# A change to a kernel

A Trainium2 kernel in Tile for eight cores. Each change is traced through the code before it is run; then its result is given, and at the end why.

## The inputs

From the reference program:

~~~python
D_MODEL = 2048
BATCH = 1
SEQ = 256
DEPTH = 1
HEAD_DIM = 128
MOBA_HEADS = 8
MOBA_BLOCK = 256
MOBA_TOPK = 3
DSA_HEADS = 8
IDX_HEADS = 16
IDX_DIM = 64
DSA_TOPK_MAX = 256
D_FF = 4 * D_MODEL
ROPE_THETA = 10000.0
Q_CHUNK = 32
RMS_EPS = 1e-6
MOBA_W = MOBA_HEADS * HEAD_DIM
DSA_W = DSA_HEADS * HEAD_DIM
IN_SIZES = (3 * MOBA_W, 3 * DSA_W, IDX_HEADS * IDX_DIM, IDX_DIM, IDX_HEADS, D_MODEL, D_MODEL)
D_IN = 3 * MOBA_W + 3 * DSA_W + IDX_HEADS * IDX_DIM + IDX_DIM + IDX_HEADS + 2 * D_MODEL
kernel_name = 'hybrid_moba_dsa_gated_block'
_drawn_inputs = setup_float32
def setup_float32(seed: int = 0) -> dict:
    key = jax.random.key(0)
    ks = jax.random.split(key, 16)
    f32 = jnp.float32
    def nrm(k, shape, fan_in, mult=1.0):
        return jax.random.normal(k, shape, f32) * (mult * fan_in ** -0.5)
    def gain(k):
        return 1.0 + 0.02 * jax.random.normal(k, (DEPTH, D_MODEL), f32)
    return {
        'x': jax.random.normal(ks[0], (BATCH, SEQ, D_MODEL), f32),
        'c': jax.random.normal(ks[1], (BATCH, D_MODEL), f32),
        'w_ada': nrm(ks[2], (DEPTH, D_MODEL, 6 * D_MODEL), D_MODEL),
        'b_ada': 0.02 * jax.random.normal(ks[3], (DEPTH, 6 * D_MODEL), f32),
        'g_pre_mix': gain(ks[4]),
        'g_post_mix': gain(ks[5]),
        'w_in': nrm(ks[6], (DEPTH, D_MODEL, D_IN), D_MODEL),
        'w_moba_out': nrm(ks[7], (DEPTH, MOBA_W, D_MODEL), MOBA_W),
        'w_dsa_out': nrm(ks[8], (DEPTH, DSA_W, D_MODEL), DSA_W),
        'w_o': nrm(ks[9], (DEPTH, D_MODEL, D_MODEL), D_MODEL),
        'g_pre_ffn': gain(ks[10]),
        'g_post_ffn': gain(ks[11]),
        'w_ff1': nrm(ks[12], (DEPTH, D_MODEL, D_FF), D_MODEL),
        'w_ff2': nrm(ks[13], (DEPTH, D_FF, D_MODEL), D_FF),
    }
def setup_float32(seed=0):
    import zlib
    import numpy as np
    out = dict(_drawn_inputs(seed))
    spreads = {}
    factors = {'g_post_mix': 5.017, 'g_pre_ffn': 19.365, 'g_post_ffn': 22.533}
    for name, (base, spread) in spreads.items():
        noise = np.random.default_rng([zlib.crc32(name.encode()), seed]).standard_normal(out[name].shape)
        drawn = base * np.exp(spread * noise) if base else spread * noise
        out[name] = __import__('jax').numpy.asarray(drawn.astype(out[name].dtype))
    for name, factor in factors.items():
        out[name] = (out[name] * factor).astype(out[name].dtype)
    return out
def setup_inputs():
    return {k: jnp.asarray(v).astype(jnp.bfloat16) for k, v in setup_float32(0).items()}
~~~

## The kernel

This version passes the check below.

~~~python
import numpy as np
import ml_dtypes
import concourse.bass as bass
from concourse import mybir
SH = ("core_a", "core_b", "hbm")
D = 2048
EPS = 1e-6
NEG = -1.0e30
def input_shard_spec():
    return {
        "w_ada": (None, SH, None),
        "c": (None, SH),
        "w_moba_out": (None, None, SH),
        "w_dsa_out": (None, None, SH),
        "w_o": (None, None, SH),
        "w_ff1": (None, None, SH),
        "w_ff2": (None, SH, None),
    }
def _tables():
    def rope(half):
        inv = np.power(10000.0, -np.arange(half, dtype=np.float32) / np.float32(half)).astype(np.float32)
        ang = np.arange(256, dtype=np.float32)[None, :] * inv[:, None]
        c, s = np.cos(ang), np.sin(ang)
        reps = 128 // half
        return np.tile(c, (reps, 1)), np.tile(s, (reps, 1))
    def perm(dim):
        half = dim // 2
        m = np.zeros((dim, dim), np.float32)
        for i in range(half):
            m[i + half, i] = -1.0
            m[i, i + half] = 1.0
        return m
    cm, sm = rope(64)
    ci, si = rope(32)
    p64 = perm(64)
    permI = np.zeros((128, 128), np.float32)
    permI[:64, :64] = p64
    permI[64:, 64:] = p64
    dupI = np.zeros((128, 128), np.float32)
    dupI[:64, :64] = np.eye(64)
    dupI[:64, 64:] = np.eye(64)
    dupP = np.zeros((128, 128), np.float32)
    dupP[:64, :64] = p64
    dupP[:64, 64:] = p64
    q = np.arange(128)
    t = np.stack([q, q + 128], 1)
    cb = np.where(np.arange(256)[None, None, :] <= t[:, :, None], 0.0, NEG).astype(np.float32)
    sel = np.zeros((128, 2, 32), np.float32)
    for p in range(128):
        for j in range(2):
            sel[p, j, j * 16 + p % 16] = 1.0
    blk = (q[:, None] // 8 == q[None, :] // 8).astype(np.float32) / D
    eye = np.eye(128, dtype=np.float32)
    rope_t = dict(ci=ci, si=si, cm=cm, sm=sm)
    mats = dict(permI=permI, dupI=dupI, dupP=dupP, sel=sel.reshape(128, 64), blk=blk, permM=perm(128),
                cb=cb.reshape(128, 512),
                cbp=cb.reshape(128, 2, 2, 8, 16).transpose(0, 1, 3, 2, 4).reshape(128, 512))
    selc = np.zeros((128, 8, 128), np.float32)
    for c in range(8):
        for p in range(128):
            selc[p, c, (p % 16) * 8 + c] = 1.0
    pidc = np.zeros((8, 128, 84), np.float32)
    for r in range(8):
        pidc[r, 64 + 2 * r, 0] = 1.0
        pidc[r, 64 + 2 * r + 1, 1] = 1.0
        pidc[r, :, 2] = 1.0 if r < 4 else 0.0
        for t16 in range(16):
            pidc[r, r * 16 + t16, 4 + t16] = 1.0
        own = np.concatenate([np.arange(16) + r * 16, np.arange(16) + r * 16 + 128])
        pidc[r, :, 20:52] = ci[:, own]
        pidc[r, :, 52:84] = si[:, own]
    return eye, rope_t, mats, selc.reshape(128, 1024), pidc
def _pack(d):
    off, cur, arrs = {}, 0, []
    for k, v in d.items():
        off[k] = (cur, v.shape[1])
        cur += v.shape[1]
        arrs.append(v)
    return off, np.concatenate(arrs, axis=1)
def kernel(tc, ins, outs):
    with tc.manual_schedule():
        _body(tc, ins, outs)
def _body(tc, ins, outs):
    nc = tc.nc
    f32, bf = mybir.dt.float32, mybir.dt.bfloat16
    A = mybir.ActivationFunctionType
    Op = mybir.AluOpType
    AX = mybir.AxisListType
    GROUP = [list(range(8))]
    sy, ac = nc.sync, nc.scalar
    V, S, G, PE = nc.vector, nc.scalar, nc.gpsimd, nc.tensor
    eye_np, rope_np, mats_np, selc_np, pidc_np = _tables()
    roff, rnp = _pack(rope_np)
    moff, mnp = _pack(mats_np)
    bfn = ml_dtypes.bfloat16
    eye_d = nc.inline_tensor(eye_np.astype(bfn), name="eye_c")
    rope_d = nc.inline_tensor(rnp, name="rope_c")
    mats_d = nc.inline_tensor(mnp.astype(bfn), name="mats_c")
    selc_d = nc.inline_tensor(selc_np.astype(bfn), name="selc_c")
    pidc_d = nc.inline_tensor(pidc_np, name="pidc_c")
    x = ins["x"][0]
    w_ada = ins["w_ada"][0]
    w_in = ins["w_in"][0]
    w_mo, w_do, w_o = ins["w_moba_out"][0], ins["w_dsa_out"][0], ins["w_o"][0]
    w_ff1, w_ff2 = ins["w_ff1"][0], ins["w_ff2"][0]
    out = outs[0][0]
    from contextlib import ExitStack
    with ExitStack() as es:
        P = es.enter_context(tc.sbuf_pool(name="persist", bufs=1))
        W = es.enter_context(tc.sbuf_pool(name="wreg", bufs=1))
        T = es.enter_context(tc.sbuf_pool(name="temp", bufs=2))
        PS = es.enter_context(tc.psum_pool(name="ps", bufs=8))
        def ps(name, shape=(128, 512), dt=f32):
            return PS.tile(list(shape), dt, name=name, tag="bank")
        def wt(name, shape, dt, kb):
            return W.tile(list(shape), dt, name=name, offset=int(kb * 1024))
        def t256(name, n=256):
            return T.tile([128, n], f32, name=name, tag="f256", bufs=8)
        def t512(name):
            return T.tile([128, 2, 256], f32, name=name, tag="f512", bufs=5)
        def pt(name, shape, dt=f32):
            return P.tile(list(shape), dt, name=name)
        def after(dma, inst):
            tc.add_manual_dep(dma.ins, inst.ins.name,
                              mybir.DependencyInfo(mybir.DependencyClass.Sync, mybir.DependencyReason.DATA),
                              reason="keeps the DMA queues short for an exchange")
            return dma
        m1r = pt("m1r", [128, 8, 32])
        m2r = [pt(f"m2r{i}", [128, 8, n]) for i, n in enumerate((32, 16, 16))]
        scr = pt("scr", [128, 2, 256])
        mkr = pt("mkr", [128, 2, 256], bf)
        yall = pt("yall", [128, 2, 8, 256], bf)
        zall = pt("zall", [128, 2, 8, 256], bf)
        oall = yall
        ssr = pt("ssr", [128, 8, 2])
        kall = pt("kall", [128, 8, 2, 32], bf)
        wall = pt("wall", [128, 8, 32])
        yL = pt("yL", [128, 2, 256], bf)
        r2r = pt("r2r", [128, 2])
        frv = zall[:].rearrange("p a r t -> p (a r t)").rearrange("p (c j n) -> p c j n", c=8, j=2)
        ofin = yall[:].rearrange("p a r t -> p (a r t)").rearrange("p (j r f) -> p j r f", j=2, r=8)
        shared = [m1r, *m2r, scr, mkr, yall, zall, ssr, yL, r2r, kall, wall[64:80]]
        warm = pt("warm", [128, 1])
        V.memset(warm[:], 1.0)
        def table(func):
            S.activation(warm[:], warm[:], func)
        eyeb = pt("eyeb", [128, 128], bf)
        vec1 = pt("vec1", [128, 128], bf)
        vec2 = pt("vec2", [34, 128], bf)
        pidc = pt("pidc", [128, 84])
        xnT = wt("xnT", [128, 16, 256], f32, 0)
        xt = wt("xt", [128, 2, 2048], bf, 16)
        wa1 = wt("wa1", [128, 2, 4096], bf, 24)
        wki = wt("wki", [128, 16, 80], bf, 40)
        wqi = wt("wqi", [128, 16, 128], bf, 42.5)
        wkh, wkl = wt("wkh", [128, 16, 80], bf, 46.5), wt("wkl", [128, 16, 80], bf, 49)
        wqh, wql = wt("wqh", [128, 16, 128], bf, 51.5), wt("wql", [128, 16, 128], bf, 55.5)
        wqkv = wt("wqkv", [128, 3, 16, 256], bf, 59.5)
        wg = wt("wg", [128, 2, 16, 256], bf, 83.5)
        for j in range(2):
            sy.dma_start(out=xt[:, j, :], in_=x[j * 128:(j + 1) * 128, :])
        ac.dma_start(out=eyeb[:], in_=eye_d[:, :])
        ac.dma_start(out=vec2[32:34, :], in_=ins["c"][0].rearrange("(n p) -> n p", p=128))
        ac.dma_start(out=vec1[0:96, :], in_=ins["b_ada"][0].rearrange("(n p) -> n p", p=128))
        ac.dma_start(out=vec1[96:112, :], in_=ins["g_pre_mix"][0].rearrange("(n p) -> n p", p=128))
        ac.dma_start(out=vec1[112:128, :], in_=ins["g_post_mix"][0].rearrange("(n p) -> n p", p=128))
        ac.dma_start(out=vec2[0:16, :], in_=ins["g_pre_ffn"][0].rearrange("(n p) -> n p", p=128))
        ac.dma_start(out=vec2[16:32, :], in_=ins["g_post_ffn"][0].rearrange("(n p) -> n p", p=128))
        table(A.Tanh)
        def kview(ap):
            return ap.rearrange("(k p) c -> p k c", p=128)
        def load_ada(dst, c0, n):
            r = []
            for kt in range(2):
                r.append(sy.dma_start(out=dst[:, kt], in_=w_ada[kt * 128:(kt + 1) * 128, c0:c0 + n]))
            return r
        for h in range(2):
            load_ada(wa1[:, :, h * 2048:(h + 1) * 2048], h * 2048, 2048)
        pid = sy.partition_id()
        sy.dma_start(out=pidc[:], in_=pidc_d[bass.ds(pid, 1), :, :].rearrange("o p c -> (o p) c"))
        sy.dma_start(out=wki[:], in_=kview(w_in[:, 7168:7248]))
        def load_wqi(hf):
            return sy.dma_start(out=wqi[:, hf * 8:(hf + 1) * 8],
                                in_=kview(w_in[hf * 1024:(hf + 1) * 1024, bass.ds(6144 + pid * 128, 128)]))
        load_wqi(0)
        cc = es.enter_context(
            tc.collective(replica_groups=GROUP, shared_outs=[s if isinstance(s, bass.AP) else s[:] for s in shared], sems=30)
        )
        sems = list(cc.sems)
        def gather(dst, src, pat, sem=None):
            s = sem if sem is not None else sems.pop(0)
            return s, cc.remote_dma_broadcast_einops(dst, src, remote_sem=s, repeat=pat)
        def a2a(dst, src, pat, sem=None):
            s = sem if sem is not None else sems.pop(0)
            return s, cc.remote_dma_broadcast_einops(dst, src, remote_sem=s, rearrange=pat)
        def rsq(ap):
            V.reciprocal(ap, ap)
            return S.activation(ap, ap, A.Sqrt)
        def sigmoid(dst, src, eng=None):
            S.activation(dst, src, A.Tanh, scale=0.5)
            (eng or V).tensor_scalar(dst, dst, 0.5, 0.5, Op.mult, Op.add)
        eyef = pt("eyef", [128, 128])
        G.tensor_copy(out=eyef[:], in_=eyeb[:])
        ones = pt("ones", [128, 128])
        G.memset(ones[:], 1.0)
        onesd = pt("onesd", [128, 1], bf)
        G.memset(onesd[:], 1.0)
        ones8 = pt("ones8", [8, 128])
        G.memset(ones8[:], 1.0 / D)
        pv = ps("pv", (128, 256), bf)
        PE.transpose(pv[:, 0:128], vec1[:], eyeb[:])
        PE.transpose(pv[:, 128:162], vec2[:], eyeb[0:34, 0:34])
        vec = pt("vec", [128, 162])
        V.tensor_copy(out=vec[:], in_=pv[:, 0:162])
        bada = vec[:, 0:96]
        g_pre, g_post = vec[:, 96:112], vec[:, 112:128]
        g2_pre, g2_post = vec[:, 128:144], vec[:, 144:160]
        ssq = pt("ssq", [128, 2])
        rx = pt("rx", [128, 2])
        dg = pt("dg", [128, 2, 128])
        sqj = wt("sqj", [128, 2048], bf, 46.5)
        S.activation(sqj[:], xt[:, 0, :], A.Square, accum_out=ssq[:, 0:1])
        th = pt("th", [128, 2])
        cs = pt("cs", [128, 2])
        csb = pt("csb", [128, 2, 2], bf)
        sigmoid(th[:], vec[:, 160:162])
        V.tensor_tensor(cs[:], th[:], vec[:, 160:162], Op.mult)
        V.tensor_copy(out=csb[:, :, 0], in_=cs[:])
        V.tensor_tensor(csb[:, :, 1], cs[:], csb[:, :, 0], Op.subtract)
        S.activation(sqj[:], xt[:, 1, :], A.Square, accum_out=ssq[:, 1:2])
        table(A.Sqrt)
        pxs = []
        xT = pt("xT", [128, 16, 256], bf)
        def xpose(g):
            px = ps("px", (128, 4, 256), bf)
            for i in range(4):
                kt = g * 4 + i
                for j in range(2):
                    PE.transpose(px[:, i, j * 128:(j + 1) * 128], xt[:, j, kt * 128:(kt + 1) * 128], eyeb[:])
            pxs.append(px)
        for g in range(4):
            xpose(g)
        def keep_clock(n):
            wm = ps("wm")
            for _ in range(n):
                PE.matmul(wm[:], lhsT=eyeb[:], rhs=xT[:, 0:2, :].rearrange("p a b -> p (a b)"), start=True, stop=True)
        V.tensor_scalar(rx[:], ssq[:], 1.0 / D, EPS, Op.mult, Op.add)
        rsq(rx[:])
        V.tensor_copy(out=xT[:, 0:4, :], in_=pxs[0][:])
        S.copy(out=xT[:, 4:8, :], in_=pxs[1][:])
        def ada_mm(pm, wa, n0, n1):
            for n in range(n0, n1):
                for kt in range(2):
                    PE.matmul(pm[:, n, :], lhsT=wa[:, kt, n * 128:(n + 1) * 128], rhs=csb[:, kt, :],
                              start=kt == 0, stop=kt == 1)
        def ada_red(pm, name):
            m = pt("m" + name, [128, 32])
            return m, V.tensor_reduce(m[:], pm[:], axis=AX.X, op=Op.add)
        def ada_gather(m, dst):
            s, inc = gather(dst[:], m[:], "R p f -> S p R f")
            cc.wait_inc(s, inc, acquire=[dst[:]])
        def ada_sum(src, b, name):
            mod = pt("mod" + name, [128, 32])
            V.tensor_reduce(mod[:], src[:].rearrange("p r n -> p n r"), axis=AX.X, op=Op.add)
            V.tensor_tensor(mod[:, 0:16], mod[:, 0:16], b[0], Op.add)
            V.tensor_tensor(mod[:, 16:32], mod[:, 16:32], b[1], Op.add)
            return mod
        pm1 = ps("pm1", (128, 32, 2))
        ada_mm(pm1, wa1, 0, 16)
        for j in range(2):
            V.tensor_scalar(dg[:, j, :], eyef[:], rx[:, j:j + 1], None, Op.mult)
        prb = ps("prb", (128, 288))
        PE.matmul(prb[:, 0:256], lhsT=ones[:], rhs=dg[:].rearrange("p a b -> p (a b)"), start=True, stop=True)
        rba = pt("rba", [128, 288])
        S.copy(out=rba[:, 0:256], in_=prb[:, 0:256])
        rb, rbo = rba[:, 0:256], rba[:, 256:288]
        rb4 = rb.rearrange("p (o t) -> p o t", o=1).broadcast_to((128, 4, 256))
        def make_xn(g, eng, src=None):
            eng.tensor_tensor(xnT[:, g * 4:g * 4 + 4, :], src[:, g * 4:g * 4 + 4, :] if src is not None else pxs[g][:], rb4, Op.mult)
        for g in (2, 3):
            S.copy(out=xT[:, g * 4:g * 4 + 4, :], in_=pxs[g][:])
        table(A.Exp)
        ada_mm(pm1, wa1, 16, 32)
        m1, m1_done = ada_red(pm1, "1")
        ada_gather(m1, m1r)
        sel16b = pt("sel16b", [128, 16], bf)
        V.tensor_copy(out=sel16b[:], in_=pidc[:, 4:20])
        dgo = pt("dgo", [128, 2, 16])
        for j in range(2):
            V.tensor_scalar(dgo[:, j, :], pidc[:, 4:20], rx[:, j:j + 1], None, Op.mult)
        make_xn(0, V)
        pxo = ps("pxo", (128, 16, 32))
        PE.matmul(prb[:, 256:288], lhsT=ones[:], rhs=dgo[:].rearrange("p a b -> p (a b)"), start=True, stop=True)
        for kt in range(16):
            for j in range(2):
                PE.matmul(pxo[:, kt, j * 16:(j + 1) * 16], lhsT=xt[:, j, kt * 128:(kt + 1) * 128], rhs=sel16b[:],
                          start=True, stop=True)
        V.tensor_copy(out=rbo, in_=prb[:, 256:288])
        kn = wt("kn", [128, 16, 32], f32, 46.5)
        for g in (2, 3):
            G.tensor_tensor(xnT[:, g * 4:g * 4 + 4, :], xT[:, g * 4:g * 4 + 4, :], rb4, Op.mult)
        after(load_wqi(1), m1_done)
        mats = pt("mats", [128, mnp.shape[1]], bf)
        ropet = pt("ropet", [128, rnp.shape[1]])
        sy.dma_start(out=mats[:], in_=mats_d[:, :])
        sy.dma_start(out=ropet[:, 0:512], in_=rope_d[:, 0:512])
        def Mb(k):
            o, n = moff[k]
            return mats[:, o:o + n]
        def Rt(k):
            o, n = roff[k]
            return ropet[:, o:o + n]
        base = sy.snap(pid * 256 + (pid >> 2) * 2048)
        def load_qkv(s):
            r = []
            for hf in range(2):
                r.append(sy.dma_start(out=wqkv[:, s, hf * 8:(hf + 1) * 8],
                                      in_=kview(w_in[hf * 1024:(hf + 1) * 1024, bass.ds(base + s * 1024, 256)])))
            return r
        load_qkv(0)
        load_qkv(1)
        def load_gate(s):
            r = []
            for hf in range(2):
                r.append(sy.dma_start(out=wg[:, s, hf * 8:(hf + 1) * 8],
                         in_=kview(w_in[hf * 1024:(hf + 1) * 1024, bass.ds(7248 + s * 2048 + pid * 256, 256)])))
            return r
        mod1 = ada_sum(m1r, (bada[:, 0:16], bada[:, 16:32]), "1")
        sh1 = mod1[:, 0:16]
        G1 = pt("G1", [128, 16])
        V.scalar_tensor_tensor(G1[:], mod1[:, 16:32], 1.0, g_pre, Op.add, Op.mult)
        sh1h = pt("sh1h", [128, 16, 2], bf)
        V.tensor_copy(out=sh1h[:, :, 0], in_=sh1)
        V.tensor_tensor(sh1h[:, :, 1], sh1, sh1h[:, :, 0], Op.subtract)
        def bc32(ap):
            return ap.rearrange("p (k o) -> p k o", o=1).broadcast_to((128, 16, 32))
        khh, khl = wt("khh", [128, 16, 32], bf, 48.5), wt("khl", [128, 16, 32], bf, 49.5)
        V.tensor_tensor(kn[:], pxo[:], rbo.rearrange("p (o t) -> p o t", o=1).broadcast_to((128, 16, 32)), Op.mult)
        V.tensor_tensor(kn[:], kn[:], bc32(G1[:]), Op.mult)
        V.tensor_tensor(kn[:], kn[:], bc32(sh1), Op.add)
        for kt in range(16):
            S.activation(wqh[:, kt, :], wqi[:, kt, :], A.Copy, scale=G1[:, kt:kt + 1])
            if kt == 4:
                S.copy(out=khh[:], in_=kn[:])
        G.tensor_tensor(khl[:], kn[:], khh[:], Op.subtract)
        for kt in range(16):
            V.scalar_tensor_tensor(wql[:, kt, :], wqi[:, kt, :], G1[:, kt:kt + 1], wqh[:, kt, :],
                                   Op.mult, Op.subtract)
        mf = pt("mf", [128, 3 * 128 + 64 + 128])
        G.tensor_copy(out=mf[:], in_=mats[:, 0:576])
        make_xn(1, G, xT)
        def Mf(k):
            o, n = moff[k]
            return mf[:, o:o + n]
        keep_clock(4)
        pbk = ps("pbk", (128, 2))
        for kt in range(16):
            PE.matmul(pbk[:], lhsT=wqi[:, kt, :], rhs=sh1h[:, kt, :], start=kt == 0, stop=kt == 15)
        pk = ps("pk", (128, 32))
        pq = ps("pq", (128, 256))
        def idx_q(part, k0, k1_):
            for kt in range(k0, k1_):
                PE.matmul(pq[:], lhsT=(wqh, wql)[part][:, kt, :], rhs=xT[:, kt, :],
                          start=part == 0 and kt == 0, stop=part == 1 and kt == 15)
        idx_q(0, 0, 8)
        for part, h_ in enumerate((khh, khl)):
            for kt in range(16):
                PE.matmul(pk[0:80, :], lhsT=wki[:, kt, :], rhs=h_[:, kt, :],
                          start=part == 0 and kt == 0, stop=part == 1 and kt == 15)
        idx_q(1, 0, 8)
        kf = pt("kf", [80, 32])
        S.copy(out=kf[:], in_=pk[0:80, :])
        s, inc = gather(wall[64:80], kf[64:80, :], "R p t -> S p R t")
        cc.wait_inc(s, inc, acquire=[wall[64:80]])
        pkd = ps("pkd", (128, 2, 32))
        PE.matmul(pkd[:, 0, :], lhsT=Mf("dupI")[0:64, :], rhs=kf[0:64, :], start=True, stop=True)
        PE.matmul(pkd[:, 1, :], lhsT=Mf("dupP")[0:64, :], rhs=kf[0:64, :], start=True, stop=True)
        idx_q(0, 8, 16)
        idx_q(1, 8, 16)
        kx = pt("kx", [128, 2, 32], bf)
        k1, k2 = pt("k1", [128, 32]), pt("k2", [128, 32])
        V.tensor_tensor(k1[:], pkd[:, 0, :], pidc[:, 20:52], Op.mult)
        V.tensor_tensor(k2[:], pkd[:, 1, :], pidc[:, 52:84], Op.mult)
        V.tensor_tensor(k1[:], k1[:], k2[:], Op.add)
        V.tensor_copy(out=kx[:, 0, :], in_=k1[:])
        k_done = V.tensor_tensor(kx[:, 1, :], k1[:], kx[:, 0, :], Op.subtract)
        s, inc = gather(kall[:].rearrange("p r a t -> p r (a t)"), kx[:].rearrange("p a t -> p (a t)"), "R p f -> S p R f")
        cc.wait_inc(s, inc, acquire=[kall[:]])
        after(sy.dma_start(out=ropet[:, 512:1024], in_=rope_d[:, 512:1024]), k_done)
        load_qkv(2)
        load_gate(0)
        bkq = pt("bkq", [128, 1])
        V.tensor_reduce(bkq[:], pbk[:], axis=AX.X, op=Op.add)
        hhi = pt("hhi", [128, 16, 256], bf)
        def make_h(k0, k1_):
            for kt in range(k0, k1_):
                if kt % 2 == 1:
                    S.activation(hhi[:, kt, :], xnT[:, kt, :], A.Identity, scale=G1[:, kt:kt + 1], bias=sh1[:, kt:kt + 1])
                else:
                    V.tensor_scalar(hhi[:, kt, :], xnT[:, kt, :], G1[:, kt:kt + 1], sh1[:, kt:kt + 1], Op.mult, Op.add)
        make_h(0, 16)
        pp = [None, None]
        def qk_proj(s_, i, k0=0, k1_=16):
            if i == 0 and k0 == 0:
                pp[s_] = ps("pp", (128, 2, 256))
            for kt in range(k0, k1_):
                PE.matmul(pp[s_][:, i, :], lhsT=wqkv[:, s_, kt, i * 128:(i + 1) * 128], rhs=hhi[:, kt, :],
                          start=kt == 0, stop=kt == 15)
        qk_proj(0, 0, 0, 8)
        qf = pt("qf", [128, 256])
        V.tensor_tensor(qf[:], pq[:], rb, Op.mult)
        V.tensor_scalar(qf[:], qf[:], bkq[:, 0:1], None, Op.add)
        prq = ps("prq", (128, 256))
        PE.matmul(prq[:], lhsT=Mf("permI"), rhs=qf[:], start=True, stop=True)
        qk = [None, None]
        cmb = Rt("cm").rearrange("p (o t) -> p o t", o=1).broadcast_to((128, 2, 256))
        smb = Rt("sm").rearrange("p (o t) -> p o t", o=1).broadcast_to((128, 2, 256))
        def rope_main(s_, pool):
            raw = T.tile([128, 2, 256], bf, name="raw")
            S.copy(out=raw[:], in_=pp[s_][:])
            pr = ps("pr", (128, 2, 256))
            PE.matmul(pr[:].rearrange("p a b -> p (a b)"), lhsT=Mb("permM"), rhs=raw[:].rearrange("p a b -> p (a b)"),
                      start=True, stop=True)
            t1, t2 = t512("t3"), t512("t4")
            res = pt(f"qk{s_}", [128, 2, 256], bf)
            if pool:
                S.copy(out=t1[:], in_=pp[s_][:])
                S.copy(out=t2[:], in_=pr[:])
                G.tensor_tensor(t1[:], t1[:], cmb, Op.mult)
                G.tensor_tensor(t2[:], t2[:], smb, Op.mult)
            else:
                V.tensor_tensor(t1[:], pp[s_][:], cmb, Op.mult)
                V.tensor_tensor(t2[:], pr[:], smb, Op.mult)
            G.tensor_tensor(res[:], t1[:], t2[:], Op.add)
            qk[s_] = res
        qt1, qt2 = t256("qt1"), t256("qt2")
        qhi = pt("qhi", [128, 256], bf)
        qlo = pt("qlo", [128, 256], bf)
        V.tensor_tensor(qt1[:], qf[:], Rt("ci"), Op.mult)
        V.tensor_tensor(qt2[:], prq[:], Rt("si"), Op.mult)
        V.tensor_tensor(qt1[:], qt1[:], qt2[:], Op.add)
        S.copy(out=qhi[:], in_=qt1[:])
        V.tensor_tensor(qlo[:], qt1[:], qhi[:], Op.subtract)
        qk_proj(0, 0, 8, 16)
        pw = ps("pw", (128, 2, 2))
        wn = pt("wn", [128, 2, 8, 16])
        G.tensor_copy(out=wn[64:80], in_=wall[64:80].rearrange("p r (j t) -> p j r t", j=2))
        for j in range(2):
            PE.matmul(pw[:, j, :], lhsT=wn[64:80, j].rearrange("p r t -> p (r t)"), rhs=pidc[64:80, 0:2], start=True, stop=True)
        wsb = pt("wsb", [128, 2, 2])
        V.tensor_copy(out=wsb[:], in_=pw[:])
        sc = wt("sc", [128, 2, 256], f32, 57.5)
        rl = []
        cb = Mb("cb").rearrange("p (j s) -> p j s", j=2)
        cbp = Mb("cbp").rearrange("p (j s) -> p j s", j=2)
        for i in range(2):
            psc = ps("psc", (128, 2, 256))
            lo_, hi_ = i * 64, i * 64 + 64
            for j in range(2):
                tt = slice(j * 128, j * 128 + 128)
                PE.matmul(psc[:, j, :], lhsT=qhi[lo_:hi_, tt], rhs=kall[lo_:hi_, :, 0, :], start=True, stop=False)
                PE.matmul(psc[:, j, :], lhsT=qhi[lo_:hi_, tt], rhs=kall[lo_:hi_, :, 1, :], start=False, stop=False)
                PE.matmul(psc[:, j, :], lhsT=qlo[lo_:hi_, tt], rhs=kall[lo_:hi_, :, 0, :], start=False, stop=True)
            r_ = t512("rl")
            S.activation(r_[:], psc[:], A.Relu)
            rl.append(r_)
            for j in range(2):
                sc_done = V.scalar_tensor_tensor(sc[:, j, :], r_[:, j, :], wsb[:, j, i:i + 1],
                                                 cbp[:, j, :] if i == 0 else sc[:, j, :], Op.mult, Op.add)
        s, inc = a2a(scr[:].rearrange("p j s -> p (j s)"), sc[:].rearrange("p j s -> p (j s)"), "R (S t) s -> S (R t) s")
        cc.wait_inc(s, inc, acquire=[scr[:]])
        qk_proj(0, 1)
        after(load_gate(1)[0], sc_done)
        wa2 = [wt("wa2a", [128, 2, 4096], bf, 32)]
        for h, c0 in enumerate((4096, 8192)):
            load_ada(wa2[0][:, :, h * 2048:(h + 1) * 2048], c0, 2048)
        pst = ps("pst", (32, 256))
        sel = Mf("sel").rearrange("p (j m) -> p j m", j=2)
        for j in range(2):
            PE.matmul(pst[:], lhsT=sel[:, j, :], rhs=scr[:, j, :], start=j == 0, stop=j == 1)
        rope_main(0, True)
        qk_proj(1, 0)
        qk_proj(1, 1)
        sc0 = pt("sc0", [32, 256])
        V.tensor_copy(out=sc0[:].rearrange("p (j r t) -> p r j t", j=2, r=8), in_=pst[:].rearrange("p (r j t) -> p r j t", r=8, j=2))
        cur = sc0
        for it in range(8):
            m8 = T.tile([32, 8], f32, name="m8")
            nxt = T.tile([32, 256], f32, name="wk")
            V.max(out=m8[:], in_=cur[:])
            mr = V.match_replace(out=nxt[:], in_to_replace=m8[:], in_values=cur[:], imm_value=-3.0e38)
            cur = nxt
            if it == 6:
                mr7 = mr
        selm = pt("selm", [32, 256], bf)
        sel_done = V.tensor_tensor(selm[:], cur[:], sc0[:], Op.not_equal)
        s, inc = gather(mkr[:, 0, :], selm[0:16, :], "R t s -> S (R t) s")
        _, inc2 = gather(mkr[:, 1, :], selm[16:32, :], "R t s -> S (R t) s", sem=s)
        cc.wait_inc(s, inc + inc2, acquire=[mkr[:]])
        rope_main(1, False)
        qT, kT = qk
        pvv = ps("pvv", (128, 2, 256))
        for j in range(2):
            for kt in range(16):
                PE.matmul(pvv[:, j, :], lhsT=hhi[:, kt, j * 128:(j + 1) * 128], rhs=wqkv[:, 2, kt, :],
                          start=kt == 0, stop=kt == 15)
        v = wt("v", [128, 2, 256], bf, 55)
        S.copy(out=v[:], in_=pvv[:])
        w1 = wt("w1", [128, 16, 1024], bf, 0)
        def load_w1(h, n=1):
            return sy.dma_start(out=w1[:, h * 2:(h + n) * 2], in_=kview(w_ff1[h * 256:(h + n) * 256, :]))
        after(load_w1(0), mr7)
        wout, wo = wt("wout", [128, 16, 256], bf, 59.5), wt("wo", [128, 16, 256], bf, 67.5)
        sy.dma_start(out=wout[:, 0:8], in_=kview(w_mo))
        sy.dma_start(out=wout[:, 8:16], in_=kview(w_do))
        sy.dma_start(out=wo[:], in_=kview(w_o))
        wa2b = [wt("wa2b0", [128, 2, 2048], bf, 75.5)]
        xL = pt("xL", [128, 2, 256], bf)
        xo = x.rearrange("(j s t) (c n) -> s (t c) j n", j=2, s=8, c=8)
        gate = []
        pgs = [None, None]
        def gate_proj(s_, m, k0=0, k1_=16):
            if m == 0 and k0 == 0:
                pgs[s_] = ps("pg", (128, 2, 256))
            for kt in range(k0, k1_):
                PE.matmul(pgs[s_][:, m, :], lhsT=wg[:, s_, kt, m * 128:(m + 1) * 128], rhs=hhi[:, kt, :],
                          start=kt == 0, stop=kt == 15)
            if m == 1 and k1_ == 16:
                gt_ = wt(f"gate{s_}", [128, 2, 256], f32, 48 + 2 * s_)
                sigmoid(gt_[:], pgs[s_][:], G)
                gate.append(gt_)
        scale = 128.0 ** -0.5
        gate_proj(0, 0)
        madd = wt("madd", [128, 2, 256], bf, 52)
        mtmp = t512("mtmp")
        V.tensor_scalar(mtmp[:], mkr[:], pidc[:, 2:3], 1.0, Op.max, Op.subtract)
        V.scalar_tensor_tensor(madd[:], mtmp[:], -NEG, cb, Op.mult, Op.add)
        units = [(i, j) for i in range(2) for j in range(2)]
        psS, st = {}, {}
        for i, j in units:
            n = 128 * (j + 1)
            p_ = ps("psS", (128, n))
            PE.matmul(p_[:], lhsT=qT[:, i, j * 128:(j + 1) * 128], rhs=kT[:, i, 0:n], start=True, stop=False)
            PE.matmul(p_[:], lhsT=eyeb[:], rhs=madd[:, j, 0:n], start=False, stop=True)
            psS[i, j] = p_
        pex, sums, pbs = {}, {}, {}
        for i, j in units:
            n = 128 * (j + 1)
            mx = T.tile([128, 1], f32, name="mx", bufs=4)
            V.tensor_reduce(mx[:], psS[i, j][:], axis=AX.X, op=Op.max)
            V.tensor_scalar(mx[:], mx[:], -scale, None, Op.mult)
            pr_, sm_ = t256("pexp", n), T.tile([128, 1], f32, name="sum", bufs=4)
            S.activation(pr_[:], psS[i, j][:], A.Exp, scale=scale, bias=mx[:], accum_out=sm_[:])
            pex[i, j], sums[i, j] = pr_, sm_
        def softmax_norm(i, j):
            pb_ = T.tile([128, 128 * (j + 1)], bf, name=f"pb{j}", bufs=2)
            V.reciprocal(sums[i, j][:], sums[i, j][:])
            V.tensor_scalar(pb_[:], pex[i, j][:], sums[i, j][:], None, Op.mult)
            pbs[i, j] = pb_
        for i, j in units[:3]:
            softmax_norm(i, j)
        gate_proj(0, 1)
        yT = pt("yT", [128, 2, 256], bf)
        y_done = None
        for i in range(2):
            PT = wt(f"PT{i}", [128, 384], bf, 53 + 0.75 * i)
            ppt = ps("ppt", (128, 384), bf)
            PE.transpose(ppt[:, 0:128], pbs[i, 0][:], eyeb[:])
            PE.transpose(ppt[:, 128:256], pbs[i, 1][:, 0:128], eyeb[:])
            PE.transpose(ppt[:, 256:384], pbs[i, 1][:, 128:256], eyeb[:])
            V.tensor_copy(out=PT[:], in_=ppt[:])
            if i == 0:
                softmax_norm(1, 1)
            gate_proj(1, 0, 4 * i, 4 * i + 4)
            po = ps("po", (128, 256))
            PE.matmul(po[:], lhsT=v[:, 0, i * 128:(i + 1) * 128], rhs=PT[:, 0:256], start=True, stop=False)
            PE.matmul(po[:, 128:256], lhsT=v[:, 1, i * 128:(i + 1) * 128], rhs=PT[:, 256:384], start=False, stop=True)
            y_done = S.copy(out=yT[:, i, :], in_=po[:])
            s, inc = gather(yall[:, i], yT[:, i, :], "R p t -> S p R t")
            cc.wait_inc(s, inc, acquire=[yall[:, i]])
        gate_proj(1, 0, 8, 16)
        gate_proj(1, 1)
        sg = gate
        table(A.Sqrt)
        after(load_w1(1), y_done)
        sh2_loads = load_ada(wa2b[0], 6144, 2048)
        zT = pt("zT", [128, 2, 256], bf)
        pab = [ps("pab", (128, 2, 256)) for _ in range(2)]
        z_done = None
        for m in range(2):
            for i in range(2):
                for br in range(2):
                    for r in range(4):
                        PE.matmul(pab[m][:, br, :], lhsT=wout[:, br * 8 + r * 2 + i, m * 128:(m + 1) * 128],
                                  rhs=yall[:, i, br * 4 + r, :], start=i == 0 and br == 0 and r == 0,
                                  stop=i == 1 and br == 1 and r == 3)
        for m in range(2):
            z1, z2 = t256("z1"), t256("z2")
            V.tensor_tensor(z1[:], pab[m][:, 0, :], sg[0][:, m, :], Op.mult)
            V.tensor_tensor(z2[:], pab[m][:, 1, :], sg[1][:, m, :], Op.mult)
            z_done = V.tensor_tensor(zT[:, m, :], z1[:], z2[:], Op.add)
            s, inc = gather(zall[:, m], zT[:, m, :], "R p t -> S p R t")
            cc.wait_inc(s, inc, acquire=[zall[:, m]])
        after(sh2_loads[1], z_done)
        sy.dma_start(out=xL[:], in_=xo[bass.ds(pid, 1)].rearrange("o p j n -> (o p) j n"))
        def ada3(h, pm=None):
            if pm is None:
                pm = ps("pm3", (128, 16, 2))
                ada_mm(pm, wa2b[h], 0, 16)
            m = pt(f"m3{h}", [128, 16])
            V.tensor_reduce(m[:], pm[:], axis=AX.X, op=Op.add)
            ada_gather(m, m2r[1 + h])
        def mod3(h, dst):
            V.tensor_reduce(dst[:], m2r[1 + h][:].rearrange("p r n -> p n r"), axis=AX.X, op=Op.add)
            V.tensor_tensor(dst[:], dst[:], bada[:, 48 + 32 * h:64 + 32 * h], Op.add)
        pm2 = ps("pm2", (128, 32, 2))
        ada_mm(pm2, wa2[0], 0, 32)
        m2, _ = ada_red(pm2, "2")
        ada_gather(m2, m2r[0])
        wa2b.append(wt("wa2b1", [128, 2, 2048], bf, 32))
        keep_clock(1)
        mod2 = ada_sum(m2r[0], (bada[:, 32:48], bada[:, 64:80]), "2")
        A1, G2, AG2 = pt("A1", [128, 16]), pt("G2", [128, 16]), pt("AG2", [128, 16])
        V.tensor_tensor(A1[:], mod2[:, 0:16], g_post, Op.mult)
        V.scalar_tensor_tensor(G2[:], mod2[:, 16:32], 1.0, g2_pre, Op.add, Op.mult)
        V.tensor_tensor(AG2[:], A1[:], G2[:], Op.mult)
        xG = xT
        def make_xg(k0, k1_):
            for kt in range(k0, k1_):
                V.tensor_scalar(xG[:, kt, :], xT[:, kt, :], G2[:, kt:kt + 1], None, Op.mult)
        yo = pt("yo", [128, 2, 256], bf)
        sq2 = pt("sq2", [128, 2, 256], bf)
        pss = ps("pss", (128, 2))
        poo = [ps("poo", (128, 256)) for _ in range(2)]
        for hf in range(2):
            for n in range(2):
                for r in range(8):
                    PE.matmul(poo[n][:], lhsT=wo[:, r * 2 + hf, n * 128:(n + 1) * 128], rhs=zall[:, hf, r, :],
                              start=hf == 0 and r == 0, stop=hf == 1 and r == 7)
        def send_yo(n):
            s, inc = gather(oall[:, n], yo[:, n, :], "R p t -> S p R t")
            cc.wait_inc(s, inc, acquire=[oall[:, n]])
        def sum_sq(n):
            for j in range(2):
                PE.matmul(pss[:, j:j + 1], lhsT=sq2[:, n, j * 128:(j + 1) * 128], rhs=onesd[:], start=n == 0 and j == 0, stop=n == 1 and j == 1)
        pm30 = ps("pm3", (128, 16, 2))
        V.tensor_copy(out=yo[:, 0, :], in_=poo[0][:])
        S.activation(sq2[:, 0, :], poo[0][:], A.Square)
        S.activation(sq2[:, 1, :], poo[1][:], A.Square)
        sum_sq(0)
        ada_mm(pm30, wa2b[0], 0, 8)
        sum_sq(1)
        ada_mm(pm30, wa2b[0], 8, 16)
        ss1 = pt("ss1", [128, 2])
        V.tensor_copy(out=ss1[:], in_=pss[:])
        s, inc = gather(ssr[:], ss1[:], "R p t -> S p R t")
        cc.wait_inc(s, inc, acquire=[ssr[:]])
        V.tensor_copy(out=yo[:, 1, :], in_=poo[1][:])
        send_yo(0)
        send_yo(1)
        for kt in range(4):
            S.activation(xG[:, kt, :], xT[:, kt, :], A.Copy, scale=G2[:, kt:kt + 1])
        def row_w(a_):
            r = []
            for hh in range(2):
                lw = T.tile([128, 16, 8], f32, name="lw", bufs=4)
                V.tensor_copy(out=lw[:], in_=a_[:].rearrange("p (o c h) -> p h o c", h=2, o=1)[:, hh].broadcast_to((128, 16, 8)))
                r.append(lw)
            return r
        def row_bc(lws, nm):
            pa = ps("pa", (128, 256))
            for hh, lw in enumerate(lws):
                PE.matmul(pa[:, hh * 128:(hh + 1) * 128], lhsT=lw[:].rearrange("p t c -> p (t c)"), rhs=eyef[:], start=True, stop=True)
            al = wt(nm, [128, 256], f32, 44 if nm == "A1L" else 45)
            S.copy(out=al[:], in_=pa[:])
            return al
        A1w = row_w(A1)
        make_xg(4, 6)
        r1 = pt("r1", [128, 2])
        V.tensor_reduce(r1[:], ssr[:].rearrange("p r j -> p j r"), axis=AX.X, op=Op.add)
        V.tensor_scalar(r1[:], r1[:], 1.0 / D, EPS, Op.mult, Op.add)
        rsq(r1[:])
        ada3(0, pm30)
        A1L = row_bc(A1w, "A1L")
        pyt = ps("pyt", (128, 2, 256), bf)
        for n in range(2):
            for j in range(2):
                PE.transpose(pyt[:, j, n * 128:(n + 1) * 128], yo[:, n, j * 128:(j + 1) * 128], eyeb[:])
        yr = pt("yr", [128, 2, 256], bf)
        yr_done = S.copy(out=yr[:], in_=pyt[:])
        s, inc = a2a(yL[:].rearrange("p j n -> p (j n)"), yr[:].rearrange("p j n -> p (j n)"), "R (S t) n -> S (t R) n")
        cc.wait_inc(s, inc, acquire=[yL[:]])
        after(load_w1(2, 2), yr_done)
        load_w1(4, 2)
        load_w1(6, 2)
        dg1 = wt("dg1", [128, 2, 128], f32, 42)
        for j in range(2):
            V.tensor_scalar(dg1[:, j, :], eyef[:], r1[:, j:j + 1], None, Op.mult)
        keep_clock(2)
        pr1 = ps("pr1", (128, 256))
        PE.matmul(pr1[:], lhsT=ones[:], rhs=dg1[:].rearrange("p a b -> p (a b)"), start=True, stop=True)
        r1b = wt("r1b", [128, 256], f32, 46)
        keep_clock(2)
        sh2, A2, sh2b = pt("sh2", [128, 16]), pt("A2", [128, 16]), pt("sh2b", [128, 16], bf)
        pb1 = ps("pb1", (128, 8))
        def b1_part(k0, k1_):
            for kt in range(k0, k1_):
                for m in range(8):
                    PE.matmul(pb1[:, m:m + 1], lhsT=w1[:, kt, m * 128:(m + 1) * 128], rhs=sh2b[:, kt:kt + 1],
                              start=kt == 0 and m == 0, stop=kt == 15 and m == 7)
        w2s = [wt(f"w2{i}", [128, 4, 2048], bf, 60 + 16 * i) for i in range(2)]
        def load_w2(ch, q):
            return sy.dma_start(out=w2s[q][:, :, ch * 512:(ch + 1) * 512],
                                in_=kview(w_ff2[q * 512:(q + 1) * 512, ch * 512:(ch + 1) * 512]))
            load_w2(ch, 0)
            load_w2(ch, 1)
        def row_sq(src, nm):
            s2 = pt(nm + "s", [128, 2])
            for j in range(2):
                jk = T.tile([128, 256], bf, name="jk")
                S.activation(jk[:], src[:, j, :], A.Square, accum_out=s2[:, j:j + 1])
            pb = ps("p" + nm, (128, 2))
            return pb, s2
        def row_mm(pb, s2):
            PE.matmul(pb[:], lhsT=Mf("blk"), rhs=s2[:], start=True, stop=True)
        def row_fin(dst, pb):
            V.tensor_scalar(dst[:], pb[:], EPS, None, Op.add)
            return rsq(dst[:])
        u = wt("u", [128, 16, 256], bf, 48)
        pf = [ps("pf", (128, 2, 256)) for _ in range(4)]
        order = [(kt % 2, kt // 2) for kt in range(16)]
        rL, r2 = pt("rL", [128, 2]), pt("r2", [128, 2])
        x1 = wt("x1", [128, 2, 256], f32, 40)
        dg2 = wt("dg2", [128, 2, 128], f32, 43)
        pb2 = s22 = None
        def u_a(q):
            n, r = order[q]
            t1 = t256("ut")
            V.scalar_tensor_tensor(t1[:], oall[:, n, r, :], AG2[:, q:q + 1], (pr1 if q < 2 else r1b)[:], Op.mult, Op.mult)
            return t1
        uts = [u_a(0)]
        S.copy(out=r1b[:], in_=pr1[:])
        pbL, sL = row_sq(yL, "rL1")
        for q in range(16):
            kt = q
            if 0 < q < 15:
                uts.append(u_a(q + 1))
            ut = uts.pop(0)
            V.tensor_tensor(u[:, kt, :], ut[:], xG[:, kt, :], Op.add)
            if q == 0:
                uts.append(u_a(1))
            if q + 6 < 16:
                make_xg(q + 6, q + 7)
            if q == 4:
                mod3(0, sh2)
                V.tensor_copy(out=sh2b[:], in_=sh2[:])
            if q < 12:
                for m in range(8):
                    PE.matmul(pf[m // 2][:, m % 2, :], lhsT=w1[:, kt, m * 128:(m + 1) * 128], rhs=u[:, kt, :],
                              start=q == 0 and m % 2 == 0, stop=False)
                if q >= 6:
                    b1_part(2 * q - 12, 2 * q - 10)
            if q == 1:
                row_mm(pbL, sL)
            if q == 3:
                row_fin(rL, pbL)
            if q == 3:
                for j in range(2):
                    S.activation(x1[:, j, :], yL[:, j, :], A.Copy, scale=rL[:, j:j + 1])
                    G.tensor_tensor(x1[:, j, :], x1[:, j, :], A1L[:], Op.mult)
                    G.tensor_tensor(x1[:, j, :], x1[:, j, :], xL[:, j, :], Op.add)
                pb2, s22 = row_sq(x1, "rL2")
            if q == 7:
                row_mm(pb2, s22)
            if q == 9:
                r2_done = row_fin(r2, pb2)
                s, inc = gather(r2r[:], r2[::8, :], "R t j -> S (R t) j")
                cc.wait_inc(s, inc, acquire=[r2r[:]])
        after(load_w2(0, 0), r2_done)
        load_w2(0, 1)
        load_ada(wa2b[1], 10240, 2048)
        for ch in range(1, 4):
            load_w2(ch, 0)
            load_w2(ch, 1)
        selc = pt("selc", [128, 8, 128], bf)
        sy.dma_start(out=selc[:].rearrange("p c m -> p (c m)"), in_=selc_d[:, :])
        for j in range(2):
            V.tensor_scalar(dg2[:, j, :], eyef[:], r2r[:, j:j + 1], None, Op.mult)
        b1 = pt("b1", [128, 8])
        pr2 = ps("pr2", (128, 256))
        PE.matmul(pr2[:], lhsT=ones[:], rhs=dg2[:].rearrange("p a b -> p (a b)"), start=True, stop=True)
        r2b = wt("r2b", [128, 256], f32, 47)
        S.copy(out=r2b[:], in_=pr2[:])
        for m in range(8):
            if m == 1:
                b1_part(12, 16)
                S.copy(out=b1[:], in_=pb1[:])
            for q, (n, r) in enumerate(order[12:]):
                kt = r * 2 + n
                PE.matmul(pf[m // 2][:, m % 2, :], lhsT=w1[:, kt, m * 128:(m + 1) * 128], rhs=u[:, kt, :],
                          start=False, stop=q == 3 and m % 2 == 1)
        act = wt("act", [128, 8, 256], bf, 56)
        prev = None
        for m in range(9):
            if m < 8:
                t1 = t256("ft")
                t2 = T.tile([128, 256], bf, name="fr", bufs=3)
                V.tensor_tensor(t1[:], pf[m // 2][:, m % 2, :], r2b[:], Op.mult)
                S.activation(t2[:], t1[:], A.Relu, bias=b1[:, m:m + 1])
            if m > 0:
                V.tensor_tensor(act[:, m - 1, :], prev[:], prev[:], Op.mult)
            prev = t2
        def fsum(pF, j, c):
            PE.matmul(pF[:], lhsT=selc[:, c, :], rhs=frv[:, c, j, :], start=c == 0, stop=c == 7)
        oo = out.rearrange("(j r t) (c n) -> j (t c) r n", j=2, r=8, c=8)
        def finish(j, pF):
            jk = T.tile([128, 256], bf, name="jk")
            s2 = pt(f"s2F{j}", [128, 1])
            S.activation(jk[:], pF[:], A.Square, accum_out=s2[:])
            return s2
        def finish_mm(s2):
            pb = ps("pb3", (128, 1))
            PE.matmul(pb[:], lhsT=Mf("blk"), rhs=s2[:], start=True, stop=True)
            return pb
        def finish_send(j, pF, pb):
            rF, fa = pt(f"rF{j}", [128, 1]), t256("fa")
            row_fin(rF, pb)
            V.tensor_tensor(fa[:], pF[:], A2L[:], Op.mult)
            of = pt(f"of{j}", [128, 256], bf)
            V.scalar_tensor_tensor(of[:], fa[:], rF[:], x1[:, j, :], Op.mult, Op.add)
            s, inc = gather(ofin[:, j], of[:], "R p f -> S p R f")
            cc.wait_inc(s, inc, acquire=[ofin[:, j]])
        def finish_out(j):
            return sy.dma_start(out=oo[j], in_=ofin[:, j])
        pFs = [None, None]
        for j in range(2):
            for ch in range(4):
                pf2 = ps("pf2", (128, 512))
                for kt in range(8):
                    PE.matmul(pf2[:], lhsT=act[:, kt, j * 128:(j + 1) * 128], rhs=w2s[kt // 4][:, kt % 4, ch * 512:(ch + 1) * 512],
                              start=kt == 0, stop=kt == 7)
                if j == 1 and ch == 1:
                    pb = finish_mm(s2)
                if j == 0 and ch == 0:
                    ada3(1)
                if j == 0 and ch == 2:
                    mod3(1, A2)
                    V.tensor_tensor(A2[:], A2[:], g2_post, Op.mult)
                    A2w = row_w(A2)
                fs = T.tile([128, 2, 256], bf, name="fs", bufs=3)
                S.copy(out=fs[:, 0, :], in_=pf2[:, 0:256])
                fs_done = V.tensor_copy(out=fs[:, 1, :], in_=pf2[:, 256:512])
                s, inc = a2a(frv[:, ch * 2:ch * 2 + 2, j, :], fs[:], "R (S t) c n -> S (R t) c n")
                cc.wait_inc(s, inc, acquire=[frv[:, ch * 2:ch * 2 + 2, j]])
                if j == 0 and ch == 3:
                    A2L = row_bc(A2w, "A2L")
                if j == 1 and ch == 0:
                    for c in range(4, 8):
                        fsum(pFs[0], 0, c)
                    s2 = finish(0, pFs[0])
                if j == 1 and ch == 1:
                    finish_send(0, pFs[0], pb)
                if j == 1 and ch == 3:
                    after(finish_out(0), fs_done)
                if ch == 2:
                    pFs[j] = ps("pF", (128, 256))
                if ch >= 2:
                    for c in range(ch * 2 - 4, ch * 2 - 2):
                        fsum(pFs[j], j, c)
        for c in range(4, 8):
            fsum(pFs[1], 1, c)
        s2 = finish(1, pFs[1])
        finish_send(1, pFs[1], finish_mm(s2))
        finish_out(1)
~~~

## The check

Each version is built for the chip and then run in the instruction-level simulator with its race detector on. The run must end, and the outputs must be finite and agree with the reference within bounds. A version can fail by a data race, a semaphore race, a deadlock, NaN or inf, wrong values, a read of memory that it has not written, or a refusal by the build. The simulator fills memory that was never written with NaN and refuses most reads of bytes that still belong to an earlier tile. Tile gives a tile its slot at its first write; tiles of one tag take their slots in the order in which the code first writes them, while other ready work may be reordered; a deadlock over slots is found when the kernel is built.

## Change 1, to the kernel above

~~~diff
--- before.py
+++ after.py
@@ -148,7 +148,7 @@
         vec1 = pt("vec1", [128, 128], bf)
         vec2 = pt("vec2", [34, 128], bf)
         pidc = pt("pidc", [128, 84])
-        xnT = wt("xnT", [128, 16, 256], f32, 0)
+        xnT = wt("xnT", [128, 16, 256], bf, 0)
         xt = wt("xt", [128, 2, 2048], bf, 16)
         wa1 = wt("wa1", [128, 2, 4096], bf, 24)
         wki = wt("wki", [128, 16, 80], bf, 40)
@@ -343,30 +343,28 @@
             if kt == 4:
                 S.copy(out=khh[:], in_=kn[:])
         G.tensor_tensor(khl[:], kn[:], khh[:], Op.subtract)
+        mf = pt("mf", [128, 3 * 128 + 64 + 128])
+        G.tensor_copy(out=mf[:], in_=mats[:, 0:576])
         for kt in range(16):
             V.scalar_tensor_tensor(wql[:, kt, :], wqi[:, kt, :], G1[:, kt:kt + 1], wqh[:, kt, :],
                                    Op.mult, Op.subtract)
-        mf = pt("mf", [128, 3 * 128 + 64 + 128])
-        G.tensor_copy(out=mf[:], in_=mats[:, 0:576])
         make_xn(1, G, xT)
         def Mf(k):
             o, n = moff[k]
             return mf[:, o:o + n]
-        keep_clock(4)
-        pbk = ps("pbk", (128, 2))
-        for kt in range(16):
-            PE.matmul(pbk[:], lhsT=wqi[:, kt, :], rhs=sh1h[:, kt, :], start=kt == 0, stop=kt == 15)
+        keep_clock(5)
         pk = ps("pk", (128, 32))
         pq = ps("pq", (128, 256))
         def idx_q(part, k0, k1_):
             for kt in range(k0, k1_):
                 PE.matmul(pq[:], lhsT=(wqh, wql)[part][:, kt, :], rhs=xT[:, kt, :],
                           start=part == 0 and kt == 0, stop=part == 1 and kt == 15)
-        idx_q(0, 0, 8)
+        idx_q(0, 0, 12)
         for part, h_ in enumerate((khh, khl)):
             for kt in range(16):
                 PE.matmul(pk[0:80, :], lhsT=wki[:, kt, :], rhs=h_[:, kt, :],
                           start=part == 0 and kt == 0, stop=part == 1 and kt == 15)
+        idx_q(0, 12, 16)
         idx_q(1, 0, 8)
         kf = pt("kf", [80, 32])
         S.copy(out=kf[:], in_=pk[0:80, :])
@@ -375,8 +373,10 @@
         pkd = ps("pkd", (128, 2, 32))
         PE.matmul(pkd[:, 0, :], lhsT=Mf("dupI")[0:64, :], rhs=kf[0:64, :], start=True, stop=True)
         PE.matmul(pkd[:, 1, :], lhsT=Mf("dupP")[0:64, :], rhs=kf[0:64, :], start=True, stop=True)
-        idx_q(0, 8, 16)
         idx_q(1, 8, 16)
+        pbk = ps("pbk", (128, 2))
+        for kt in range(16):
+            PE.matmul(pbk[:], lhsT=wqi[:, kt, :], rhs=sh1h[:, kt, :], start=kt == 0, stop=kt == 15)
         kx = pt("kx", [128, 2, 32], bf)
         k1, k2 = pt("k1", [128, 32]), pt("k2", [128, 32])
         V.tensor_tensor(k1[:], pkd[:, 0, :], pidc[:, 20:52], Op.mult)
@@ -394,22 +394,24 @@
         hhi = pt("hhi", [128, 16, 256], bf)
         def make_h(k0, k1_):
             for kt in range(k0, k1_):
-                if kt % 2 == 1:
+                if kt % 3 == 2:
                     S.activation(hhi[:, kt, :], xnT[:, kt, :], A.Identity, scale=G1[:, kt:kt + 1], bias=sh1[:, kt:kt + 1])
                 else:
                     V.tensor_scalar(hhi[:, kt, :], xnT[:, kt, :], G1[:, kt:kt + 1], sh1[:, kt:kt + 1], Op.mult, Op.add)
-        make_h(0, 16)
+        make_h(0, 4)
         pp = [None, None]
+        hord = [0, 1, 2, 3, *range(8, 16), 4, 5, 6, 7]
         def qk_proj(s_, i, k0=0, k1_=16):
             if i == 0 and k0 == 0:
                 pp[s_] = ps("pp", (128, 2, 256))
-            for kt in range(k0, k1_):
+            for q in range(k0, k1_):
+                kt = hord[q]
                 PE.matmul(pp[s_][:, i, :], lhsT=wqkv[:, s_, kt, i * 128:(i + 1) * 128], rhs=hhi[:, kt, :],
-                          start=kt == 0, stop=kt == 15)
-        qk_proj(0, 0, 0, 8)
+                          start=q == 0, stop=q == 15)
         qf = pt("qf", [128, 256])
         V.tensor_tensor(qf[:], pq[:], rb, Op.mult)
         V.tensor_scalar(qf[:], qf[:], bkq[:, 0:1], None, Op.add)
+        make_h(8, 10)
         prq = ps("prq", (128, 256))
         PE.matmul(prq[:], lhsT=Mf("permI"), rhs=qf[:], start=True, stop=True)
         qk = [None, None]
@@ -440,8 +442,10 @@
         V.tensor_tensor(qt2[:], prq[:], Rt("si"), Op.mult)
         V.tensor_tensor(qt1[:], qt1[:], qt2[:], Op.add)
         S.copy(out=qhi[:], in_=qt1[:])
+        make_h(10, 16)
+        make_h(4, 8)
         V.tensor_tensor(qlo[:], qt1[:], qhi[:], Op.subtract)
-        qk_proj(0, 0, 8, 16)
+        qk_proj(0, 0, 0, 10)
         pw = ps("pw", (128, 2, 2))
         wn = pt("wn", [128, 2, 8, 16])
         G.tensor_copy(out=wn[64:80], in_=wall[64:80].rearrange("p r (j t) -> p j r t", j=2))
@@ -469,6 +473,7 @@
                                                  cbp[:, j, :] if i == 0 else sc[:, j, :], Op.mult, Op.add)
         s, inc = a2a(scr[:].rearrange("p j s -> p (j s)"), sc[:].rearrange("p j s -> p (j s)"), "R (S t) s -> S (R t) s")
         cc.wait_inc(s, inc, acquire=[scr[:]])
+        qk_proj(0, 0, 10, 16)
         qk_proj(0, 1)
         after(load_gate(1)[0], sc_done)
         wa2 = [wt("wa2a", [128, 2, 4096], bf, 32)]
@@ -490,7 +495,7 @@
             V.max(out=m8[:], in_=cur[:])
             mr = V.match_replace(out=nxt[:], in_to_replace=m8[:], in_values=cur[:], imm_value=-3.0e38)
             cur = nxt
-            if it == 6:
+            if it == 7:
                 mr7 = mr
         selm = pt("selm", [32, 256], bf)
         sel_done = V.tensor_tensor(selm[:], cur[:], sc0[:], Op.not_equal)
~~~

### Trace

1. The diff, hunk by hunk.
 - `xnT` becomes `bf`; offset 0 KiB, shape `[128,16,256]`.
 - `mf` and its G copy move before the V loop that writes `wql`. `keep_clock(4)` becomes 5. The 16 `pbk` matmuls leave that place. `idx_q(0,0,8)` becomes `(0,0,12)`, and `idx_q(0,12,16)` follows the `pk` group.
 - `idx_q(0,8,16)` is dropped; `pbk` is written after `idx_q(1,8,16)`. Tag "bank", 8 slots.
 - `make_h` sends `kt % 3 == 2` to S. `make_h(0,16)` becomes `(0,4)`. `hord` is new. `qk_proj(0,0,0,8)` goes; `make_h(8,10)` follows `qf`.
 - `make_h(10,16)` and `make_h(4,8)` come before `qlo`; `qk_proj(0,0,0,10)` replaces `(0,0,8,16)`.
 - `qk_proj(0,0,10,16)` comes after the score exchange.
 - `mr7` is taken at `it == 7`.

2. `xnT` bytes. The size was 16·256·4 = 16384 B (0 to 16 KiB); it is now 8192 B (0 to 8 KiB). Does any other tile rely on 8 to 16 KiB? `xt` starts at 16 and `w1` covers 0 to 32 KiB. `w1` is first written by `load_w1(0)`, behind every `make_h` in the code, so the old tiles are released by readers that come earlier. The shrink leaves a hole and overlaps nothing new.

3. `xnT` operands. Writers are `make_xn(0, V)` (PSUM `pxs[0]` bf16 times f32 `rb4`), G for groups 2 and 3, and G for group 1 from `xT`. All write bf16 into SBUF; G reads `xT` and `rba`, both SBUF, so the Trainium skill's ban on GpSimd touching PSUM is kept. The readers are only the two forms in `make_h`, with f32 `[128,1]` scalars `G1` and `sh1`. A bf16 input there is legal, since the vector and scalar engines convert to fp32 on read. No reduction or accumulation writes a bf16 output here.

4. Values from the rounding. Does bf16 `xnT` reach a discrete choice? The index scores use `xT`, `wqh`, `wql`, `kn`, `khh` and `khl`, none of which reads `xnT`. The top-k selection is therefore untouched. MoBA has SEQ 256 with block 256, so one block and no choice. What changes is `hhi`, already bf16: one further rounding of relative size about 2^-9 before the scale and shift. It feeds q, k, v and the gates, roughly a factor √2 on an error that `hhi` already carries. The bound is not printed, so a small doubt stays.

5. `mf` moved. The G order was `khl`, `mf`, `make_xn(1)`; it is the same after, because only V instructions were crossed. Its source `mats` comes from a DMA already issued. `Mf` is first used in `pkd`, after the write. The tile also keeps its place among the persistent tiles.

6. `pq` group. The trips are: `(0, kt=0)` with start, then `(0,1..11)`, the `pk` group in another bank, `(0,12..15)`, `(1,0..7)`, the two `pkd` matmuls, then `(1,8..15)` with stop at 15. All 32 terms appear once: 12+4+8+8 = 32. The start is first and the stop last. Do `pk` or `pkd` clear its bits? Each is its own "bank" tile, and per the Trainium skill `first_mm` clears only the bank holding the output. The sum is whole.

7. `pbk` moved. It reads `wqi` and `sh1h`; who overwrites `wqi` (42.5 to 46.5 KiB)? `wa2a` at 32 to 48 KiB does, from `load_ada(wa2[0]...)`, much later in the code. The reader `V.tensor_reduce(bkq[:], pbk[:] ...)` still follows the new write. V does `k1`, `k2`, `kx`, then `bkq`; PE does `pkd`, `idx_q(1,8,16)`, `pbk`. No PE instruction up to there waits on a V result behind `bkq`, since `pkd` needs only `kf` (S) and `mf` (G).

8. Slot order. The first writes in tag "bank" are: pv, px×4, pm1, prb, pxo (eight), then wm, pq, pk, pkd, pbk, prq, pp, pw, psc, psc, pst. In turn:
 - wm can take pv, freed by `vec`; px0 is freed by the `xT` copy and `make_xn(0)`, which leaves a slot for pq.
 - px1 to px3 are freed by S copies, which leaves slots for pk, pkd and pbk.
 - pm1 is freed by `ada_red`, prb by `rba` and `rbo`, and pxo by `kn`, which leaves slots for prq, pp and pw.
 - wm has no reader, pq is freed by `qf` and pk by `kf`, which leaves slots for psc0, psc1 and pst.
 
 Does a release depend on a PE instruction behind its claimant? `qf` needs pq finished and `bkq` needs pbk; both PE groups are earlier. `pp` is held until `rope_main(0)`; for pr and the later pp, pkd and pbk have been released. No cycle appears.

9. `make_h` coverage. Ranges 0–3, 8–9, 10–15 and 4–7 give 4+2+6+4 = 16, each once. S takes 2, 5, 8, 11, 14; V takes the other eleven. Group 1 (`kt` 4 to 7) comes last, and its writer `make_xn(1, G, xT)` is early on G, before the `wn` copy that waits for `wall`. V's `make_h(4,8)` ahead of `qlo` thus waits only for G work with no dependence on `qlo`.

10. `qk_proj` with `hord`. `hord` is 0–3, 8–15, 4–7: length 16. In `(0,0,0,10)` q=0 is kt 0 with start, q=4 is kt 8, q=9 is kt 13. In `(0,0,10,16)` q=10 is kt 14, q=12 is kt 4, q=15 is kt 7 with stop. Weight and `hhi` use the same `kt`. All of `hhi` is written in the code before the first of these calls, so no read precedes its write.

11. Open group in `pp`. Between the halves PE runs `pw` and the `psc` groups, in other banks. `qk_proj(0,1)` writes columns 256 to 511 of the same bank with start; does it clear the first half's bits too soon? It follows q=15 of i=0 on PE, and the skill has matmuls start and complete in program order, so the first sum is complete and its data stay. `pp[0]` is allocated at `i == 0 and k0 == 0`; the `k0=10` call reuses it. The default calls for `pp[1]` start with k0=0.

12. Engine cycle around the scores. PE: `prq` (needs `qf`), `qk_proj(0,0,0,10)` (needs `hhi` and the first weights), `pw`, then `psc` (needs `qhi`, `qlo`, `kall`). V: `qf`, its `make_h` parts, `qt1`, `qt2` (needs `prq`), more `make_h`, `qlo`, `wsb`. PE reaches `prq` with only `qf` needed, and V reaches `qlo` without any of `qk_proj`. S copies `qhi` before its `hhi` 11, 14 and 5. No loop forms. `qk_proj(0,0,10,16)` after the exchange needs only local data.

13. Exchange order and `sc`. The gathers and waits keep their order, so `sems.pop(0)` hands out the same semaphores. `sc` at 57.5 to 59.5 KiB overlays `wql` (55.5 to 59.5); the last `wql` read is `idx_q(1,8,16)`, on PE before `psc`, and `sc` is written after `psc`.

14. `mr7` at `it == 7`. The loop runs 0 to 7, so the name is bound on the last trip. `load_w1(0)` then waits for the final `match_replace`, a V instruction ahead in the code which depends on `sc0`, not on any later sync-queue load. The loads behind it (`wout`, `wo`) are used later still. Only timing moves.

15. `keep_clock(5)` adds one matmul into `wm`, which nobody reads; its operand `xT[:, 0:2]` is written.

16. Weighing. No order, slot or coverage fault was found. The riskiest new access is the split `pp` group with reordered `hhi` reads; it closes on `make_h(4, 8)` standing before `qk_proj(0, 0, 0, 10)` and on `start=q == 0, stop=q == 15`. The remaining risk is the extra rounding in `xnT`, which reaches no selection. The forecast is a pass.

Verdict before the run: it passes the check (chance of passing: 93 in 100).

### Result

The version passed the check.

## Why change 1 passed

A near version read memory that it had not written, or went out of bounds:

~~~text
concourse.bass_interp.WorkerFailure: Worker process crashed during simulation: 1 (exit code 1), 2 (exit code 1), 3 (exit code 1), 4 (exit code 1), 5 (exit code 1), 6 (exit code 1), 7 (exit code 1), 8 (exit code 1)
Worker 1 raised RuntimeError: Attempt to read data for sbuf tensor hhi_525 (id: 64) accessed memory that's uninitialized
(The other workers' errors are in this exception's `raised`, and on stderr.)
~~~

From that version to this one:

~~~diff
--- before.py
+++ after.py
@@ -415,5 +415,4 @@
         prq = ps("prq", (128, 256))
         PE.matmul(prq[:], lhsT=Mf("permI"), rhs=qf[:], start=True, stop=True)
-        qk_proj(0, 0, 0, 10)
         qk = [None, None]
         cmb = Rt("cm").rearrange("p (o t) -> p o t", o=1).broadcast_to((128, 2, 256))
@@ -447,4 +446,5 @@
         make_h(4, 8)
         V.tensor_tensor(qlo[:], qt1[:], qhi[:], Op.subtract)
+        qk_proj(0, 0, 0, 10)
         pw = ps("pw", (128, 2, 2))
         wn = pt("wn", [128, 2, 8, 16])
~~~

The change could most easily have broken at the first reader of `hhi`. `make_h(0, 16)` used to fill all sixteen slices before any projection. Now slices are filled by `make_h(0, 4)`, `make_h(8, 10)`, `make_h(10, 16)` and `make_h(4, 8)`, while `hord = [0, 1, 2, 3, *range(8, 16), 4, 5, 6, 7]` fixes the reading order.

`qk_proj(0, 0, 0, 10)` reads slices 0–3 and 8–13. It stands after `make_h(10, 16)`, so each slice has a writer earlier in the code for Tile to wait on.

The near version placed that call right after the `prq` matmul, where only 0–3 and 8–9 were written. Positions q=6 to 9, slices 10 to 13, had no earlier writer, so no dependency held the matmul back. The message names `hhi_525` as "uninitialized"; it does not name the slice, but slice 10 is the likely first. The deciding rule comes from the code and the message: a read is ordered only behind writes traced before it.

The split sum also holds: `start=q == 0, stop=q == 15` follows the position, so the start is the first matmul issued in the `pp` bank. The second half starts only after q=15, and the TensorE skill page says matmuls complete in program order.

On a chip. No chip run of this version is shown, and a pass in the simulator leaves that open.

The trace in hindsight. The forecast was right. Step 10 decided it: "All of `hhi` is written in the code before the first of these calls", with q=9 at kt 13, is exactly what the near version lacks. Steps 9 and 11 support it: sixteen slices, 5 on S and 11 on V, and one start per half.

The counts recomputed hold: 16384 and 8192 bytes, 12+4+8+8 = 32 terms in `pq`, and `hord` of length 16. 

Step 8's slot order is worked by hand; the pass shows that the build found no deadlock. Step 4 left a doubt over the bf16 `xnT`; the pass settles that the values stay within the check's bounds for these inputs.

To carry over. When a producer loop is split and its consumer's index order is permuted, list the indices each consumer call reads and check that the code writes every one of them earlier. Check also that start and stop follow the issue position, not the permuted index.
